# Conv phase: the residual split of the streamed weight slabs handed from VectorE to GpSimd

A Trainium2 kernel in raw Bass, reviewed for correctness before it was run.

## The reference

~~~python
import jax
import jax.numpy as jnp
from jax import lax
import numpy as np
D_MODEL = 1024
BATCH = 1
SEQ = 512
DEPTH = 2
DEC_BATCH = 8
DEC_SEQ = 4
PAST_LEN = 256
PAGE_SIZE = 128
N_MIXERS = 2
N_CONV_LAYERS = (DEPTH + N_MIXERS - 1) // N_MIXERS
N_NSA_LAYERS = DEPTH // N_MIXERS
CONV_WIDTH = 31
N_HEADS = 16
HEAD_DIM = D_MODEL // N_HEADS
KV_GROUPS = 4
GROUP_SIZE = N_HEADS // KV_GROUPS
N_BRANCH = 3
CMP_BLOCK = 32
CMP_STRIDE = 16
CMP_HIDDEN = 2 * HEAD_DIM
SEL_BLOCK = 64
N_SELECT = 16
WINDOW = 512
Q_BLOCK = 64
D_FF = 4 * D_MODEL
PLE_DIM = 256
ROPE_THETA = 10000.0
EPS = 1e-6
Q_COLS = N_HEADS * HEAD_DIM
KV_COLS = 2 * N_BRANCH * KV_GROUPS * HEAD_DIM
GATE_COLS = N_BRANCH * N_HEADS
NSA_IN_COLS = Q_COLS + KV_COLS + GATE_COLS
kernel_name = 'hybrid_conformer_nsa_decode_step'
def rmsnorm(x, g):
    xf = x.astype(jnp.float32)
    y = xf * lax.rsqrt(jnp.mean(xf * xf, axis=-1, keepdims=True) + EPS)
    return (y * g.astype(jnp.float32)).astype(x.dtype)
def rope(x, pos):
    half = x.shape[-1] // 2
    inv = ROPE_THETA ** (-jnp.arange(half, dtype=jnp.float32) / half)
    ang = pos[:, None] * inv[None, :]
    c = jnp.cos(ang)[:, None, :]
    s = jnp.sin(ang)[:, None, :]
    xf = x.astype(jnp.float32)
    x1, x2 = xf[..., :half], xf[..., half:]
    return jnp.concatenate([x1 * c - x2 * s, x2 * c + x1 * s], axis=-1).astype(x.dtype)
def masked_softmax(s, mask):
    s = jnp.where(mask, s.astype(jnp.float32), -jnp.inf)
    m = jnp.max(s, axis=-1, keepdims=True)
    m = jnp.where(jnp.isfinite(m), m, 0.0)
    e = jnp.exp(s - m)
    d = jnp.sum(e, axis=-1, keepdims=True)
    return e / jnp.where(d > 0, d, 1.0)
def conv_module(u, state, w_in, b_in, w_dw, b_dw, ln_g, ln_b, w_out, b_out):
    a = u @ w_in + b_in
    glu = a[..., :D_MODEL] * jax.nn.sigmoid(a[..., D_MODEL:])
    xin = jnp.concatenate([state.astype(glu.dtype), glu], axis=1)
    y = lax.conv_general_dilated(xin, w_dw[:, None, :], window_strides=(1,), padding='VALID',
                                 dimension_numbers=('NWC', 'WIO', 'NWC'),
                                 feature_group_count=D_MODEL) + b_dw
    yf = y.astype(jnp.float32)
    mu = jnp.mean(yf, axis=-1, keepdims=True)
    var = jnp.mean(jnp.square(yf - mu), axis=-1, keepdims=True)
    yn = (yf - mu) * lax.rsqrt(var + EPS) * ln_g.astype(jnp.float32) + ln_b.astype(jnp.float32)
    z = jax.nn.silu(yn).astype(u.dtype) @ w_out + b_out
    return z, xin[:, -(CONV_WIDTH - 1):]
def compress(x, pe, w1, w2):
    b, l, g, dh = x.shape
    n_chunk = -(-l // CMP_STRIDE)
    xp = jnp.pad(x, ((0, 0), (0, n_chunk * CMP_STRIDE - l), (0, 0), (0, 0)))
    ch = xp.reshape(b, n_chunk, CMP_STRIDE, g, dh)
    r = CMP_BLOCK // CMP_STRIDE
    n_cmp = n_chunk - r + 1
    blocks = jnp.concatenate([ch[:, o:o + n_cmp] for o in range(r)], axis=2)
    blocks = blocks + pe[:, None, :]
    flat = blocks.transpose(0, 1, 3, 2, 4).reshape(b, n_cmp, g, CMP_BLOCK * dh)
    return jax.nn.gelu(flat @ w1) @ w2
def cover_matrix(n_cmp, n_sel):
    cs = np.arange(n_cmp) * CMP_STRIDE
    ss = np.arange(n_sel) * SEL_BLOCK
    m = (cs[:, None] < ss[None, :] + SEL_BLOCK) & (cs[:, None] + CMP_BLOCK > ss[None, :])
    return jnp.asarray(m, dtype=jnp.float32)
def nsa_mixer(u, q_offset, pk_c, pv_c, pk_s, pv_s, kw_buf, vw_buf,
              w_in, b_gate, pe_k, pe_v, wk1, wk2, wv1, wv2, w_o):
    b, s, _ = u.shape
    proj = u @ w_in
    q = proj[..., :Q_COLS].reshape(b, s, N_HEADS, HEAD_DIM)
    kv = proj[..., Q_COLS:Q_COLS + KV_COLS].reshape(b, s, 2 * N_BRANCH, KV_GROUPS, HEAD_DIM)
    gates = jax.nn.sigmoid(proj[..., Q_COLS + KV_COLS:] + b_gate).reshape(b, s, KV_GROUPS, GROUP_SIZE, N_BRANCH)
    qpos = q_offset + jnp.arange(s, dtype=jnp.int32)
    fpos = qpos.astype(jnp.float32)
    q_c = q.reshape(b, s, KV_GROUPS, GROUP_SIZE, HEAD_DIM)
    q_r = rope(q, fpos).reshape(b, s, KV_GROUPS, GROUP_SIZE, HEAD_DIM)
    k_c, v_c = kv[:, :, 0], kv[:, :, 1]
    k_s, v_s = rope(kv[:, :, 2], fpos), kv[:, :, 3]
    k_w, v_w = rope(kv[:, :, 4], fpos), kv[:, :, 5]
    ck = compress(jnp.concatenate([pk_c, k_c], axis=1), pe_k, wk1, wk2)
    cv = compress(jnp.concatenate([pv_c, v_c], axis=1), pe_v, wv1, wv2)
    n_cmp = ck.shape[1]
    c_end = jnp.arange(n_cmp, dtype=jnp.int32) * CMP_STRIDE + (CMP_BLOCK - 1)
    ks_all = jnp.concatenate([pk_s, k_s], axis=1)
    vs_all = jnp.concatenate([pv_s, v_s], axis=1)
    l_k = ks_all.shape[1]
    n_sel = -(-l_k // SEL_BLOCK)
    pad = n_sel * SEL_BLOCK - l_k
    def to_sel_blocks(a):
        a = jnp.pad(a, ((0, 0), (0, pad), (0, 0), (0, 0)))
        return a.reshape(b, n_sel, SEL_BLOCK, KV_GROUPS, HEAD_DIM).transpose(0, 3, 1, 2, 4)
    ks_blk = to_sel_blocks(ks_all)
    vs_blk = to_sel_blocks(vs_all)
    cover = cover_matrix(n_cmp, n_sel)
    n_top = min(N_SELECT, n_sel)
    bidx = jnp.arange(b)[:, None, None, None]
    gidx = jnp.arange(KV_GROUPS)[None, :, None, None]
    blk = jnp.arange(n_sel, dtype=jnp.int32)
    wb = kw_buf.shape[1]
    wpad = jnp.zeros((b, WINDOW - wb, KV_GROUPS, HEAD_DIM), k_w.dtype)
    kwa = jnp.concatenate([wpad, kw_buf, k_w], axis=1)
    vwa = jnp.concatenate([wpad, vw_buf, v_w], axis=1)
    qb = Q_BLOCK if s % Q_BLOCK == 0 else s
    n_blk = s // qb
    scale = HEAD_DIM ** -0.5
    def body(xs):
        q_b, qr_b, g_b, n = xs
        start = n * qb
        qp = q_offset + start + jnp.arange(qb, dtype=jnp.int32)
        s_c = jnp.einsum('bqgrd,bngd->bqgrn', q_b, ck) * scale
        p_c = masked_softmax(s_c, (c_end[None, :] <= qp[:, None])[None, :, None, None, :])
        o_c = jnp.einsum('bqgrn,bngd->bqgrd', p_c, cv)
        imp = jnp.einsum('bqgrn,ns->bqgs', p_c, cover)
        cur = qp // SEL_BLOCK
        forced = (blk[None, :] == 0) | (blk[None, :] == cur[:, None]) | (blk[None, :] == cur[:, None] - 1)
        future = blk[None, :] > cur[:, None]
        score = jnp.where(future[None, :, None, :], -jnp.inf,
                          jnp.where(forced[None, :, None, :], jnp.inf, imp))
        _, top = lax.top_k(score, n_top)
        top = top.transpose(0, 2, 1, 3)
        kb = ks_blk[bidx, gidx, top]
        vb = vs_blk[bidx, gidx, top]
        kpos = top[..., None] * SEL_BLOCK + jnp.arange(SEL_BLOCK, dtype=jnp.int32)
        m_s = (kpos <= qp[None, None, :, None, None]).transpose(0, 2, 1, 3, 4)
        m_s = m_s.reshape(b, qb, KV_GROUPS, 1, n_top * SEL_BLOCK)
        s_s = jnp.einsum('bqgrd,bgqksd->bqgrks', qr_b, kb).reshape(b, qb, KV_GROUPS, GROUP_SIZE, n_top * SEL_BLOCK) * scale
        p_s = masked_softmax(s_s, m_s).reshape(b, qb, KV_GROUPS, GROUP_SIZE, n_top, SEL_BLOCK)
        o_s = jnp.einsum('bqgrks,bgqksd->bqgrd', p_s, vb)
        kw_b = lax.dynamic_slice_in_dim(kwa, start, WINDOW + qb, axis=1)
        vw_b = lax.dynamic_slice_in_dim(vwa, start, WINDOW + qb, axis=1)
        wpos = q_offset - WINDOW + start + jnp.arange(WINDOW + qb, dtype=jnp.int32)
        m_w = (wpos[None, :] >= 0) & (wpos[None, :] <= qp[:, None]) & (wpos[None, :] > qp[:, None] - WINDOW)
        s_w = jnp.einsum('bqgrd,bkgd->bqgrk', qr_b, kw_b) * scale
        p_w = masked_softmax(s_w, m_w[None, :, None, None, :])
        o_w = jnp.einsum('bqgrk,bkgd->bqgrd', p_w, vw_b)
        return g_b[..., 0:1] * o_c + g_b[..., 1:2] * o_s + g_b[..., 2:3] * o_w
    def to_blocks(a):
        return jnp.moveaxis(a.reshape((b, n_blk, qb) + a.shape[2:]), 1, 0)
    o = lax.map(body, (to_blocks(q_c), to_blocks(q_r), to_blocks(gates), jnp.arange(n_blk, dtype=jnp.int32)))
    o = jnp.moveaxis(o, 0, 1).reshape(b, s, Q_COLS).astype(u.dtype)
    keep = min(WINDOW, l_k)
    return o @ w_o, (k_c, v_c, k_s, v_s, kwa[:, -keep:], vwa[:, -keep:])
def gather_pages(pool, page_table):
    g = pool[page_table]
    return g.reshape(page_table.shape[0], page_table.shape[1] * pool.shape[1], pool.shape[2], pool.shape[3])
def channel_and_ple(h, p_i, g_pre, g_post, w_ff_in, w_ff_out, w_pg, w_pp):
    u = rmsnorm(h, g_pre)
    f = jnp.square(jax.nn.relu(u @ w_ff_in)) @ w_ff_out
    h = h + rmsnorm(f, g_post)
    return h + jax.nn.sigmoid(h @ w_pg) * (p_i @ w_pp)
def setup_inputs(seed: int = 0) -> dict:
    key = jax.random.key(seed)
    keys = iter(jax.random.split(key, 64))
    def nrm(shape, scale=1.0):
        return jax.random.normal(next(keys), shape, jnp.float32) * scale
    def gain(shape):
        return 1.0 + nrm(shape, 0.02)
    n_pages = PAST_LEN // PAGE_SIZE
    n_used = DEC_BATCH * n_pages
    n_pool = n_used + max(1, n_used // 4)
    wb = min(WINDOW, PAST_LEN)
    pool = (N_NSA_LAYERS, n_pool, PAGE_SIZE, KV_GROUPS, HEAD_DIM)
    win = (N_NSA_LAYERS, DEC_BATCH, wb, KV_GROUPS, HEAD_DIM)
    page_table = jax.random.permutation(next(keys), n_pool)[:n_used].reshape(DEC_BATCH, n_pages).astype(jnp.int32)
    return {
        'x_prompt': nrm((BATCH, SEQ, D_MODEL)),
        'x_sample': nrm((DEC_BATCH, DEC_SEQ, D_MODEL)),
        'state_conv': nrm((N_CONV_LAYERS, DEC_BATCH, CONV_WIDTH - 1, D_MODEL), 0.5),
        'cache_k_cmp': nrm(pool),
        'cache_v_cmp': nrm(pool),
        'cache_k_sel': nrm(pool),
        'cache_v_sel': nrm(pool),
        'state_k_win': nrm(win),
        'state_v_win': nrm(win),
        'page_table': page_table,
        'p_prompt': nrm((DEPTH, BATCH, SEQ, PLE_DIM)),
        'p_sample': nrm((DEPTH, DEC_BATCH, DEC_SEQ, PLE_DIM)),
        'norm_mix_pre': gain((DEPTH, D_MODEL)),
        'norm_mix_post': gain((DEPTH, D_MODEL)),
        'norm_ffn_pre': gain((DEPTH, D_MODEL)),
        'norm_ffn_post': gain((DEPTH, D_MODEL)),
        'conv_w_in': nrm((N_CONV_LAYERS, D_MODEL, 2 * D_MODEL), D_MODEL ** -0.5),
        'conv_b_in': nrm((N_CONV_LAYERS, 2 * D_MODEL), 0.02),
        'conv_w_dw': nrm((N_CONV_LAYERS, CONV_WIDTH, D_MODEL), CONV_WIDTH ** -0.5),
        'conv_b_dw': nrm((N_CONV_LAYERS, D_MODEL), 0.02),
        'conv_ln_g': gain((N_CONV_LAYERS, D_MODEL)),
        'conv_ln_b': nrm((N_CONV_LAYERS, D_MODEL), 0.02),
        'conv_w_out': nrm((N_CONV_LAYERS, D_MODEL, D_MODEL), D_MODEL ** -0.5),
        'conv_b_out': nrm((N_CONV_LAYERS, D_MODEL), 0.02),
        'nsa_w_in': nrm((N_NSA_LAYERS, D_MODEL, NSA_IN_COLS), D_MODEL ** -0.5),
        'nsa_b_gate': nrm((N_NSA_LAYERS, GATE_COLS), 0.02),
        'nsa_pe_k': nrm((N_NSA_LAYERS, CMP_BLOCK, HEAD_DIM), 0.5),
        'nsa_pe_v': nrm((N_NSA_LAYERS, CMP_BLOCK, HEAD_DIM), 0.5),
        'nsa_wk_c1': nrm((N_NSA_LAYERS, CMP_BLOCK * HEAD_DIM, CMP_HIDDEN), (CMP_BLOCK * HEAD_DIM) ** -0.5),
        'nsa_wk_c2': nrm((N_NSA_LAYERS, CMP_HIDDEN, HEAD_DIM), CMP_HIDDEN ** -0.5),
        'nsa_wv_c1': nrm((N_NSA_LAYERS, CMP_BLOCK * HEAD_DIM, CMP_HIDDEN), (CMP_BLOCK * HEAD_DIM) ** -0.5),
        'nsa_wv_c2': nrm((N_NSA_LAYERS, CMP_HIDDEN, HEAD_DIM), CMP_HIDDEN ** -0.5),
        'nsa_w_o': nrm((N_NSA_LAYERS, Q_COLS, D_MODEL), Q_COLS ** -0.5),
        'ffn_w_in': nrm((DEPTH, D_MODEL, D_FF), D_MODEL ** -0.5),
        'ffn_w_out': nrm((DEPTH, D_FF, D_MODEL), D_FF ** -0.5),
        'ple_w_gate': nrm((DEPTH, D_MODEL, D_MODEL), D_MODEL ** -0.5),
        'ple_w_proj': nrm((DEPTH, PLE_DIM, D_MODEL), PLE_DIM ** -0.5),
    }
def reference(x_prompt, x_sample, state_conv, cache_k_cmp, cache_v_cmp, cache_k_sel, cache_v_sel,
              state_k_win, state_v_win, page_table, p_prompt, p_sample,
              norm_mix_pre, norm_mix_post, norm_ffn_pre, norm_ffn_post,
              conv_w_in, conv_b_in, conv_w_dw, conv_b_dw, conv_ln_g, conv_ln_b, conv_w_out, conv_b_out,
              nsa_w_in, nsa_b_gate, nsa_pe_k, nsa_pe_v, nsa_wk_c1, nsa_wk_c2, nsa_wv_c1, nsa_wv_c2, nsa_w_o,
              ffn_w_in, ffn_w_out, ple_w_gate, ple_w_proj):
    past_len = page_table.shape[1] * cache_k_cmp.shape[2]
    n_p = x_prompt.shape[0]
    hp, hs = x_prompt, x_sample
    conv_p, conv_s, nsa_p, nsa_s = [], [], [], []
    for i in range(DEPTH):
        j = i // N_MIXERS
        up = rmsnorm(hp, norm_mix_pre[i])
        us = rmsnorm(hs, norm_mix_pre[i])
        if i % N_MIXERS == 0:
            cw = (conv_w_in[j], conv_b_in[j], conv_w_dw[j], conv_b_dw[j],
                  conv_ln_g[j], conv_ln_b[j], conv_w_out[j], conv_b_out[j])
            mp, st_p = conv_module(up, jnp.zeros((n_p, CONV_WIDTH - 1, D_MODEL), up.dtype), *cw)
            ms, st_s = conv_module(us, state_conv[j], *cw)
            conv_p.append(st_p)
            conv_s.append(st_s)
        else:
            nw = (nsa_w_in[j], nsa_b_gate[j], nsa_pe_k[j], nsa_pe_v[j],
                  nsa_wk_c1[j], nsa_wk_c2[j], nsa_wv_c1[j], nsa_wv_c2[j], nsa_w_o[j])
            empty = jnp.zeros((n_p, 0, KV_GROUPS, HEAD_DIM), up.dtype)
            mp, st_p = nsa_mixer(up, 0, empty, empty, empty, empty, empty, empty, *nw)
            pkc = gather_pages(cache_k_cmp[j], page_table)
            pvc = gather_pages(cache_v_cmp[j], page_table)
            pks = gather_pages(cache_k_sel[j], page_table)
            pvs = gather_pages(cache_v_sel[j], page_table)
            ms, st_s = nsa_mixer(us, past_len, pkc, pvc, pks, pvs, state_k_win[j], state_v_win[j], *nw)
            nsa_p.append(st_p)
            nsa_s.append(st_s)
        fw = (norm_ffn_pre[i], norm_ffn_post[i], ffn_w_in[i], ffn_w_out[i], ple_w_gate[i], ple_w_proj[i])
        hp = channel_and_ple(hp + rmsnorm(mp, norm_mix_post[i]), p_prompt[i], *fw)
        hs = channel_and_ple(hs + rmsnorm(ms, norm_mix_post[i]), p_sample[i], *fw)
    conv_state_p = jnp.stack(conv_p)
    conv_state_s = jnp.stack(conv_s)
    k_cmp_p = jnp.stack([st[0] for st in nsa_p])
    v_cmp_p = jnp.stack([st[1] for st in nsa_p])
    k_sel_p = jnp.stack([st[2] for st in nsa_p])
    v_sel_p = jnp.stack([st[3] for st in nsa_p])
    k_win_p = jnp.stack([st[4] for st in nsa_p])
    v_win_p = jnp.stack([st[5] for st in nsa_p])
    k_cmp_s = jnp.stack([st[0] for st in nsa_s])
    v_cmp_s = jnp.stack([st[1] for st in nsa_s])
    k_sel_s = jnp.stack([st[2] for st in nsa_s])
    v_sel_s = jnp.stack([st[3] for st in nsa_s])
    k_win_s = jnp.stack([st[4] for st in nsa_s])
    v_win_s = jnp.stack([st[5] for st in nsa_s])
    return (hp, hs, conv_state_p, k_cmp_p, v_cmp_p, k_sel_p, v_sel_p, k_win_p, v_win_p,
            conv_state_s, k_cmp_s, v_cmp_s, k_sel_s, v_sel_s, k_win_s, v_win_s)
_drawn_inputs = setup_inputs
def setup_inputs(seed=0):
    import zlib
    import numpy as np
    out = dict(_drawn_inputs(seed))
    spreads = {}
    factors = {'norm_mix_post': 3.177,
     'norm_ffn_pre': 3.463,
     'norm_ffn_post': 10.506,
     'conv_ln_g': 9.103,
     'conv_ln_b': 20.968,
     'nsa_b_gate': 22.583,
     'conv_b_out': 16.485}
    for name, (base, spread) in spreads.items():
        noise = np.random.default_rng([zlib.crc32(name.encode()), seed]).standard_normal(out[name].shape)
        drawn = base * np.exp(spread * noise) if base else spread * noise
        out[name] = jnp.asarray(drawn.astype(out[name].dtype))
    for name, factor in factors.items():
        out[name] = (out[name] * factor).astype(out[name].dtype)
    return out
~~~

## The kernel before

This version passed the check below.

Parts that the change does not touch are left out, as marked.

~~~python
from contextlib import ExitStack
import concourse.bass as bass
from concourse import mybir
F32 = mybir.dt.float32
F32R = mybir.dt.float32r
BF16 = mybir.dt.bfloat16
I32 = mybir.dt.int32
ALU = mybir.AluOpType
ACT = mybir.ActivationFunctionType
AX = mybir.AxisListType
ds = bass.ds
P = 128
D = 1024
NC = D // P
SEQ = 512
DB, DT = 8, 4
NS = DB * DT
T = SEQ + NS
HT = T // 2
NH, HD, KG = 16, 64, 4
GQ = NH // KG
PAST, PAGE = 256, 128
NPAGE = PAST // PAGE
NPOOL = 20
CW = 31
PE_TAPS = 8
LAST_TAPS = 14
FF = 4 * D
PLE = 256
CH = 128
NSLABCOL = 256
SLAB = NC * NSLABCOL
EPS = 1e-6
SCALE = HD ** -0.5
NEG = -1e30
FLOOR = -1e28
XP = CW - 1 + SEQ
XS = (CW - 1 + DT) * DB
XC = XP + XS
QT = SEQ // P
NTT = QT + 1
NCMP_P = 32
XTC = 2 * DB * 16 + 8
C_ID, C_ROT, C_COS, C_SIN = 0, 128, 256, 256 + T
C_TC = C_SIN + T
C_TS = C_TC + NTT * 32
C_HM = C_TS + NTT * 32
C_NM = C_HM + 48
C_CMS = C_NM + 4 * 32
C_CAU = C_CMS + 32
C_CMP = C_CAU + 128
C_SEL = C_CMP + QT * 32
C_ONE = C_SEL + 4 * 128
C_ALL = C_ONE + 128
V_MPRE, V_MPOST, V_FPRE, V_FPOST = 0, 16, 32, 48
V_BIN, V_BDW, V_LNG, V_LNB, V_BOUT = 64, 80, 88, 96, 104
V_ALL = 112
# ... lines 58 to 79 left out
def trunk(nc, a, o):
    ctx = ExitStack()
    with ctx:
# ... lines 83 to 100 left out
        def sem(name):
            return ctx.enter_context(nc.semaphore(name))
        raw_at = top[0]
        RAW = [sb(f"w_raw{i}", [P, SLAB]) for i in range(2)]
        wh_at = top[0]
        WH = [sb(f"w_hi{i}", [P, SLAB], F32R) for i in range(2)]
        wl_at = top[0]
        WL = [sb(f"w_lo{i}", [P, SLAB], F32R) for i in range(2)]
        R = sb("resid", [P, NC, T])
        x_at = top[0]
        XH = sb("x_hi", [P, NC, T], F32R)
        XL = sb("x_lo", [P, NC, T], F32R)
        h_at = top[0]
        HH = sb("hid_hi", [P, NC, T], F32R)
        HL = sb("hid_lo", [P, NC, T], F32R)
        f_at = top[0]
        F = sb("sub_out", [P, NC, T])
        g_at = top[0]
        G = sb("ple_proj", [P, NC, T])
        end_at = top[0]
        t_at = top[0]
        TMP = [sb(f"tmp{i}", [P, T]) for i in range(4)]
        RS = sb("rstd", [P, T])
        QV = sb("inv_var", [P, T])
        CST = sb("consts", [P, C_ALL])
        VEC = sb("vecs", [P, V_ALL])
        WDW = sb("w_dw", [P, NC, 32])
        p_at = top[0]
        PH = sb("ple_hi", [P, 2, T], F32R)
        PL = sb("ple_lo", [P, 2, T], F32R)
        IDB = sb("ident_bf", [P, P], BF16)
        CAUB = sb("causal_bf", [P, P], BF16)
        CMPB = sb("cmpmask_bf", [P, QT * 32], BF16)
        NMB = sb("newmask_bf", [P, 4 * 32], BF16)
        CMSB = sb("cmpmask_s_bf", [P, 32], BF16)
        SS5 = sb("rowstat", [P, 8])
        ID = CST[:, C_ID:C_ID + P]
        ONE = CST[:, C_ONE:C_ONE + P]
# ... lines 139 to 160 left out
        CVS = sb("cv_s", [32, 4, 256])
        GT = sb("gates_tok", [P, NTT, 48])
        GROW = sb("gates_row", [P, 4, 3])
        KNS = sb("k_newT", [P, 2, 2, 32])
        WC2 = sb("wc2", [P, 2, HD])
        PEB = sb("pe_bias", [P, 2])
        SM = sb("soft_small", [P, 2, 16])
        PGT = sb("page_table", [1, DB * NPAGE], I32)
# ... lines 169 to 177 left out
        CACHED = []
# ... lines 179 to 187 left out
        QA, QB = [None] * 3, [None] * 3
# ... lines 189 to 195 left out
        KA, KB = (KA0, KA1), (KB0, KB1)
# ... lines 197 to 213 left out
        PS = ctx.enter_context(nc.psum_tensor("ps", [P, 8, 512], F32))
# ... lines 215 to 224 left out
        S = {n: sem(n) for n in (
# ... lines 226 to 253 left out
        STAGES = [(glu_cols(a["conv_w_in"][0]), 8), (cols(a["conv_w_out"][0]), 4)]
# ... lines 255 to 270 left out
        N_SLABS = sum(n for _, n in STAGES)
        FFN_B = 4 * 16 + 8 + 8
        B_CONV, B_CONVO, B_FFN0 = 2, 18, 26
        B_Q = B_FFN0 + FFN_B
        B_KV = B_Q + 8
        B_WO = B_KV + 6 * NTT
# ... lines 277 to 280 left out
        def split_hi(act, s, par, half, before):
            act.wait_ge(w_raw[par], half * 32 + 32)
            act.wait_ge(blk_full, before)
            act.activation(WH[par][:, :], RAW[par][:, :], ACT.Copy).then_inc(w_hi, 1)
        def split_lo(dve, s, par):
            dve.wait_ge(w_hi, s + 1)
            dve.tensor_tensor(WL[par][:, :], RAW[par][:, :], WH[par][:, :].bitcast(F32), ALU.subtract)\
# ... lines 288 to 298 left out
        HALVES = (slice(0, HT), slice(HT, T))
# ... lines 300 to 316 left out
        N_DG = 4
# ... lines 318 to 337 left out
        def dve_split_ahead(dve, i, s0, h):
            split_lo(dve, i * 2 + (s0 + h + 1), (s0 + h + 1) % 2)
        def loop_pairs(eng, n, body, last=False):
            with eng.Fori(0, n // 2 - (1 if last else 0)) as i:
# ... lines 342 to 344 left out
        STAT = PS[:, 4:6, 0:HT]
# ... lines 346 to 447 left out
        PLE_S = PS[:, 6, 0:2 * NS].rearrange("p (c n) -> p c n", c=2)
        def ffn_act(act, L, l, s0, b0, nx, nr, nsq, nstd, last):
# ... lines 450 to 478 left out
            act.wait_ge(blk_free, b + 8)
            def gate(i, final):
                for h in range(2):
                    if not (final and h == 1):
                        act_split_ahead(act, i, s + 1, b + 8, h)
                    for mb in range(2):
# ... lines 485 to 488 left out
        def ffn_dve(dve, L, l, s0, b0, nx, nr, gpost, nsq, nstd, last):
            h0 = 32 * l
            L(dve.memset(F[:, :, :], 0.0))
            with dve.Fori(0, 4) as q:
# ... lines 493 to 495 left out
                for j in range(8):
                    split_lo(dve, q * 8 + (s0 + j + 1), (s0 + j + 1) % 2)
                    for mb in range(2):
                        c = 2 * (j % 4) + mb
# ... lines 500 to 520 left out
            s, b = s0 + 32, b0 + 64
            split_lo(dve, s + 1, (s + 1) % 2)
            dve.wait_ge(stores_pool, 16 * conv_states_n)
            for mb in range(NC):
                dve.wait_ge(blk_full, b + mb + 1)
                L.count[blk_free] = b + mb
                L(dve.tensor_copy(two(G[:, mb, :]), blk(mb % 2)), blk_free)
            def gate(i, final):
                for h in range(2):
                    if not (final and h == 1):
                        dve_split_ahead(dve, i, s + 1, h)
                    for mb in range(2):
# ... lines 533 to 560 left out
        N_KV_ST = 6 + 4 + 2 * DB
# ... lines 562 to 585 left out
        def nsa_sample_loads(sp, t):
            KSN, VSN, KWN, VWN = CACHED[t % 2]
# ... lines 588 to 595 left out
        N_ATT_LD = 16 * 2 * (2 * NPAGE + 2)
        SK = S_NSA + 4
# ... lines 598 to 654 left out
        def proj_dve(dve, L):
# ... lines 656 to 668 left out
            with dve.Fori(0, 3) as i:
                for h in range(2):
                    dve_split_ahead(dve, i, SK, h)
            split_lo(dve, S_CMP + 1, (S_CMP + 1) % 2)
        def proj_pool(pool, L):
            L(pool.memset(GT[:, QT, :], 0.0))
# ... lines 675 to 693 left out
        PEV = PS[:, 0, 0:32].rearrange("p (v i) -> p i v", v=2)
# ... lines 695 to 718 left out
        N_KT = 9
        GROUPS = [(kv, g) for kv in range(2) for g in range(3)]
        def group_banks(g):
            return 4 if g < 2 else 2
        def cmp_pe(pe):
# ... lines 724 to 756 left out
            for n, (kv, g) in enumerate(GROUPS):
# ... lines 758 to 768 left out
                N = 256 if g < 2 else P
# ... lines 770 to 804 left out
        def cmp_act(act, L):
# ... lines 806 to 812 left out
            for n, (kv, g) in enumerate(GROUPS):
# ... lines 814 to 826 left out
                N = 256 if g < 2 else P
# ... lines 828 to 855 left out
        def samp_pe(pe):
# ... lines 857 to 861 left out
            for t in range(4):
                pe.wait_ge(ld_att[t % 2], N_ATT_LD * (t // 2 + 1))
                KSN, VSN, KWN, VWN = CACHED[t % 2]
# ... lines 865 to 965 left out
        CK = NC
        N_S, N_T = 6 * CK, 6 * CK
        LEAD = 8
# ... lines 969 to 1118 left out
        def prompt_dve(dve, L):
# ... lines 1120 to 1212 left out
            out(CK - 1)
            split_lo(dve, S_WO, S_WO % 2)
        def prompt_pool(pool, L):
            L(pool.memset(BDK[:, :, :], 0.0))
# ... lines 1217 to 1410 left out
                m = pe.transpose(PS[:, 7, c * NS:(c + 1) * NS], XTOK[0:NS, QT, c * P:(c + 1) * P], ID[0:NS, 0:NS])
            m.then_inc(S["bank_full"], 1)
            pe.wait_ge(x_ready, NC)
            pe.wait_ge(S["xs_lo"], 1)
            pe.drain().then_inc(phase, 1)
            def states():
                pe.wait_ge(S["ld_state"], 16)
                pe.wait_ge(S["bank_free"], 2)
                for c in range(NC):
                    if c >= 4:
                        pe.wait_ge(S["st_used"], c - 3)
                    for h in range(2):
                        m = pe.transpose(PS[:, 4 + c % 4, h * 120:(h + 1) * 120], STT[:, h, c * P:(c + 1) * P], ID[0:120, 0:120])
                    m.then_inc(S["st_full"], 1)
            def pair(i):
                for h in range(2):
                    half_pair(i, h)
            def half_pair(i, h):
                for mb in range(2):
                    pe_block(pe, h, mb, i * 4 + (B_CONV + 2 * h + mb), i * 2 + (S_CONV + h), mb,
                             XH, XL, None, 0, width=P, mb_step=D)
            pe.drain().then_inc(S["diag_used"], N_DG)
            half_pair(0, 0)
            states()
            half_pair(0, 1)
            with pe.Fori(1, 4) as i:
                taps_pe(pe, i - 1)
                pair(i)
            taps_pe(pe, 3, LAST_TAPS)
            pe.wait_ge(S["conv_done"], NC)
            for h, (c0, n) in enumerate(((SEQ, CW - 1), (XP + (CW - 1) * DB, NS))):
                for half in range(2):
                    for c in range(4):
                        m = pe.transpose(PS[0:n, 4 + 2 * h + half, c * P:(c + 1) * P], XIN[:, half * 4 + c, c0:c0 + n], ID)
                    m.then_inc(S["bank_full"], 1)
            end_phase(pe, 2)
            for c in range(NC):
                m = pe_ones(pe, F[:, c, :], c == 0, c == NC - 1)
            m.then_inc(S["stat_ready"], 1)
            stat_pe(pe, 0, 1)
            pe_linear(pe, 4, S_CONVO, B_CONVO, x_ready, 8 * 1)
            end_phase(pe, 3)
            stat_pe(pe, 1, 2)
            ffn_pe(pe, 0, S_FFN0, B_FFN0, 2, 2, 3)
            end_phase(pe, 4)
            nsa_pe(pe)
            for tt in range(NTT):
                rows = P if tt < QT else NS
                for half in range(2):
                    i = 2 * tt + half
                    if i >= 4:
                        pe.wait_ge(S["y_rows"], i - 3)
                    for c in range(4):
                        m = pe.transpose(PS[0:rows, 4 + i % 4, c * P:(c + 1) * P],
                                         R[:, half * 4 + c, tt * P:tt * P + rows], ID)
                    m.then_inc(S["y_full"], 1)
        @block.scalar
        def _(act):
            L = Link(act, chain["act"])
            act.preload_act_table_set("sqrt_and_others")
            act.wait_ge(S["masks"], 1)
            for tt in range(NTT):
                act.wait_ge(ld_x[tt], 16)
                rows = P if tt < QT else NS
                L(act.activation(JNK[0:rows, :], XTOK[0:rows, tt, :], ACT.Square, accum_out=SS5[0:rows, tt:tt + 1]),
                  S["row_sq"])
            act.wait_ge(S["row_rstd"], 1)
            L(act.activation(SS5[:, 0:NTT], SS5[:, 0:NTT], ACT.Sqrt), S["row_sq"])
            split_hi(act, 0, 0, 0, B_CONV)
            act.wait_ge(S["bank_free"], 1)
            for c in range(NC):
                act.wait_ge(S["bank_full"], 3 + c)
                L(act.activation(XH[:, c, 0:SEQ], PS[:, c % 4, :], ACT.Copy, scale=vec(V_MPRE + c)), S["xh_ready"])
            act.wait_ge(S["bank_full"], 11)
            L(act.activation(TMP[0][:, 0:256], PS[:, 7, 0:256], ACT.Copy), S["row_sq"])
            act.wait_ge(S["row_rstd"], 3)
            L(act.activation(XH[:, :, SEQ:T], TMP[0][:, 0:256].rearrange("p (c n) -> p c n", c=NC), ACT.Copy), S["xs_hi"])
            split_hi(act, 1, 1, 0, 2)
            end_phase(act, 1)
            def glu_pair(i, final):
                for h in range(2):
                    b = B_CONV + 2 * h
                    act.wait_ge(S["glu_used"], i * 2 + (h + 1))
                    c = i * 2 + h
                    act.wait_ge(blk_full, i * 4 + (b + 1))
                    act.activation(two(TMP[2 * h][:, :]), blk(0), ACT.Identity,
                                   bias=VEC[:, ds(c + V_BIN, 1)]).then_inc(blk_free, 1)
                    act.wait_ge(blk_full, i * 4 + (b + 2))
                    act.activation(two(TMP[2 * h + 1][:, :]), blk(1), ACT.Sigmoid,
                                   bias=VEC[:, ds(c + V_BIN + NC, 1)]).then_inc(blk_free, 1)
                    if not (final and h):
                        split_hi(act, i * 2 + (2 + h), h, i + 1, i * 4 + (b + 2))
            glu_pair(0, False)
            with act.Fori(1, 3) as i:
                diags_act(act, i - 1)
                glu_pair(i, False)
            diags_act(act, 2)
            glu_pair(3, True)
            diags_act(act, 3, LAST_TAPS)
            act.wait_ge(S["bank_full"], 15)
            for h, n in enumerate((CW - 1, NS)):
                for half in range(2):
                    L(act.activation(CST_OUT[0:n, h, half * 512:(half + 1) * 512], PS[0:n, 4 + 2 * h + half, :], ACT.Copy),
                      S["cs_rows"])
            end_phase(act, 2)
            act.wait_ge(S["mean_ready"], 1)
            for c in range(NC):
                act.wait_ge(S["mean_ready"], 1 + c)
                if c >= 2:
                    act.wait_ge(S["sq_used"], c - 1)
                L(act.activation(TMP[c % 2][:, :], F[:, c, :], ACT.Square), S["sq_ready"], wait=False)
            std_act(act, L, S["stat_used"], 2)
            for c in range(NC):
                act.wait_ge(S["silu_ready"], c + 1)
                L(act.activation(TMP[c % 2][:, :], TMP[c % 2][:, :], ACT.Silu, scale=vec(V_LNG + c), bias=vec(V_LNB + c)))
                L(act.activation(XH[:, c, :], TMP[c % 2][:, :], ACT.Copy), S["xh_ready"], wait=False)
            with act.Fori(0, 2) as i:
                for h in range(2):
                    act_split_ahead(act, i, S_CONVO, B_CONVO, h)
                    for mb in range(2):
                        c = i * 4 + (2 * h + mb)
                        act.wait_ge(blk_full, i * 4 + (B_CONVO + 2 * h + mb + 1))
                        act.activation(F[:, ds(c, 1), :].rearrange("p o (h n) -> p (o h) n", h=2), blk(mb), ACT.Identity,
                                       bias=VEC[:, ds(c + V_BOUT, 1)]).then_inc(blk_free, 1)
            end_phase(act, 3)
            stat_act(act, L, F, 1)
            std_act(act, L, S["stat_used"], 3)
            residual_act(act, L, V_FPRE, 0, 2, True, 0)
            ffn_act(act, L, 0, S_FFN0, B_FFN0, 2, 1, 2, 2, False)
            end_phase(act, 4)
            nsa_act(act, L)
            for i in range(2 * NTT):
                rows = P if i // 2 < QT else NS
                act.wait_ge(S["y_full"], i + 1)
                L(act.activation(YTOK[0:rows, i // 2, (i % 2) * 512:(i % 2) * 512 + 512], PS[0:rows, 4 + i % 4, :], ACT.Copy),
                  S["y_rows"])
        @block.vector
        def _(dve):
            L = Link(dve, chain["dve"])
            L(dve.memset(SS5[:, :], 1.0), S["masks"])
            for tt in range(QT):
                for h in range(2):
                    dve.wait_ge(S["x_rows"], 2 * tt + h + 1)
                    L(dve.tensor_copy(R[:, 4 * h:4 * h + 4, tt * P:(tt + 1) * P],
                                      PS[:, 2 * (tt % 2) + h, :].rearrange("p (c n) -> p c n", c=4)), S["r_rows"], wait=False)
            dve.wait_ge(S["x_rows"], 2 * QT + 1)
            L(dve.tensor_copy(R[:, :, SEQ:T], PS[:, 6, 0:256].rearrange("p (c n) -> p c n", c=NC)), S["r_rows"], wait=False)
            dve.wait_ge(S["row_sq"], NTT)
            L(dve.tensor_scalar(SS5[:, 0:NTT], SS5[:, 0:NTT], 1.0 / D, EPS, ALU.mult, ALU.add), S["row_rstd"])
            dve.wait_ge(S["row_sq"], NTT + 1)
            L(dve.reciprocal(SS5[:, 0:NTT], SS5[:, 0:NTT]), S["row_rstd"])
            for tt in range(NTT):
                rows = P if tt < QT else NS
                L(dve.tensor_scalar(XTOK[0:rows, tt, :], XTOK[0:rows, tt, :], SS5[0:rows, tt:tt + 1], None, ALU.mult), S["x_scaled"],
                  wait=False)
            dve.wait_ge(S["bank_full"], 1)
            L(dve.tensor_copy(VEC[:, :], PS[:, 4, 0:V_ALL]), S["bank_free"])
            dve.wait_ge(S["bank_full"], 2)
            L(dve.tensor_copy(WDW[:, :, 0:CW], PS[:, 5, 0:256].rearrange("p (c j) -> p c j", j=32)[:, :, 0:CW]), S["bank_free"],
              wait=False)
            for c in range(NC):
                dve.wait_ge(S["xh_ready"], c + 1)
                L(dve.scalar_tensor_tensor(XL[:, c, 0:SEQ], PS[:, c % 4, :], vec(V_MPRE + c), XH[:, c, 0:SEQ].bitcast(F32),
                                           ALU.mult, ALU.subtract), x_ready, wait=False)
            dve.wait_ge(S["row_sq"], NTT + 2)
            tv = TMP[0][:, 0:256].rearrange("p (c n) -> p c n", c=NC)
            L(dve.tensor_tensor(tv, tv, VEC[:, V_MPRE:V_MPRE + NC].rearrange("p (c o) -> p c o", o=1).broadcast_to([P, NC, NS]),
                                ALU.mult), S["row_rstd"])
            dve.wait_ge(S["xs_hi"], 1)
            L(dve.tensor_tensor(XL[:, :, SEQ:T], tv, XH[:, :, SEQ:T].bitcast(F32), ALU.subtract), S["xs_lo"], wait=False)
            dve.wait_ge(S["ld_const"], 16)
            L(dve.tensor_copy(IDB[:, :], CST[:, C_ID:C_ID + P]), S["masks"])
            L(dve.tensor_copy(CAUB[:, :], CST[:, C_CAU:C_CAU + P]), S["masks"])
            L(dve.tensor_copy(CMPB[:, :], CST[:, C_CMP:C_CMP + QT * 32]), S["masks"])
            L(dve.tensor_copy(NMB[:, :], CST[:, C_NM:C_NM + 128]), S["masks"])
            L(dve.tensor_copy(CMSB[:, :], CST[:, C_CMS:C_CMS + 32]), S["masks"])
            for c in range(NC):
                dve.wait_ge(S["st_full"], c + 1)
                L(dve.tensor_copy(XIN[:, c, XP:XP + 240].rearrange("p (j b) -> p b j", b=DB),
                                  PS[:, 4 + c % 4, 0:240].rearrange("p (b j) -> p b j", b=DB)), S["st_used"], wait=False)
            dve.drain().then_inc(S["glu_used"], 2)
            L.count[S["glu_used"]] = 2
            dve.drain().then_inc(S["tap_used"], 2)
            L.count[S["tap_used"]] = 2
            end_phase(dve, 1)
            split_lo(dve, 1, 1)
            def windows(x):
                x = x[:, XP:XC]
                return bass.AP(x.tensor, x.offset, [x.ap[0], [1, NS], [DB, CW]])
            def conv_pair(i, final):
                dve.wait_ge(blk_free, i * 4 + (B_CONV + 4))
                xin, y = [], []
                for h in range(2):
                    ta, tg = TMP[2 * h], TMP[2 * h + 1]
                    xin.append(XIN[:, ds(i * 2 + h, 1), :].rearrange("p o n -> p (o n)"))
                    y.append(F[:, ds(i * 2 + h, 1), :].rearrange("p o n -> p (o n)"))
                    L(dve.tensor_tensor(xin[h][:, CW - 1:XP], ta[:, 0:SEQ], tg[:, 0:SEQ], ALU.mult), wait=False)
                    L(dve.tensor_tensor(xin[h][:, XP + 240:XC].rearrange("p (t b) -> p b t", b=DB),
                                        ta[:, SEQ:T].rearrange("p (b t) -> p b t", b=DB),
                                        tg[:, SEQ:T].rearrange("p (b t) -> p b t", b=DB), ALU.mult), S["glu_used"])
                for h in range(1 if final else 2):
                    split_lo(dve, i * 2 + (2 + h), h)
                before, prod, taps = {}, {}, LAST_TAPS if final else PE_TAPS
                for j in range(taps, CW):
                    for h in range(2):
                        c = i * 2 + h
                        w = WDW[:, ds(c, 1), j:j + 1].rearrange("p o n -> p (o n)")
                        out, x = y[h][:, 0:SEQ], xin[h][:, j:j + SEQ]
                        if j == taps:
                            ins = dve.tensor_scalar(out, x, w, VEC[:, ds(c + V_BDW, 1)], ALU.mult, ALU.add)
                        else:
                            L.need(before[h])
                            ins = dve.scalar_tensor_tensor(out, x, w, out, ALU.mult, ALU.add)
                        L(ins, wait=False)
                        before[h] = L.last()
                for h in range(2):
                    p = PRD[:, h, :].rearrange("p (n j) -> p n j", j=CW)
                    w = WDW[:, ds(i * 2 + h, 1), 0:CW].broadcast_to([P, NS, CW])
                    L(dve.tensor_tensor(p, windows(xin[h]), w, ALU.mult), wait=False)
                    prod[h] = L.last()
                for h in range(2):
                    p, s = PRD[:, h, :].rearrange("p (n j) -> p n j", j=CW), y[h][:, SEQ:T].rearrange("p (b t) -> p t b", b=DB)
                    L.need(prod[h])
                    L(dve.tensor_reduce(s, p.rearrange("p (t b) j -> p t b j", b=DB), AX.X, ALU.add), wait=False)
                    prod[h] = L.last()
                for h in range(2):
                    L.need(prod[h])
                    L(dve.tensor_scalar(y[h][:, SEQ:T], y[h][:, SEQ:T], VEC[:, ds(i * 2 + h + V_BDW, 1)], None, ALU.add), wait=False)
                for h in range(2):
                    dve.wait_ge(S["tap_full"], i * 2 + (h + 1))
                    L.need(before[h])
                    L(dve.tensor_tensor(y[h][:, 0:SEQ], y[h][:, 0:SEQ], PS[:, 4 + 2 * h, :], ALU.add), S["tap_used"], wait=False)
                dve.drain().then_inc(S["conv_done"], 2)
            with dve.Fori(0, 3) as i:
                L.loop(i, dve_chain=2 + 2 * (CW - PE_TAPS) + 6, glu_used=2, tap_used=2)
                conv_pair(i, False)
            L.end(3)
            conv_pair(3, True)
            end_phase(dve, 2)
            dve.wait_ge(S["stat_ready"], 1)
            L(dve.tensor_scalar(two(TMP[3][:, :]), STAT, 1.0 / D, None, ALU.mult), S["stat_used"])
            for c in range(NC):
                L(dve.tensor_tensor(F[:, c, :], F[:, c, :], TMP[3][:, :], ALU.subtract), S["mean_ready"], wait=False)
            rstd_dve(dve, L, 0, 0)
            for c in range(NC + 1):
                if 2 <= c < NC:
                    dve.wait_ge(x_ready, NC + c - 1)
                if c < NC:
                    L(dve.tensor_tensor(TMP[c % 2][:, :], F[:, c, :], RS[:, :], ALU.mult), S["silu_ready"], wait=False)
                if c:
                    dve.wait_ge(S["xh_ready"], NC + c)
                    L(dve.tensor_tensor(XL[:, c - 1, :], TMP[(c - 1) % 2][:, :], XH[:, c - 1, :].bitcast(F32),
                                        ALU.subtract), x_ready, wait=False)
            with dve.Fori(0, 2) as i:
                for h in range(2):
                    dve_split_ahead(dve, i, S_CONVO, h)
            end_phase(dve, 3)
            rstd_dve(dve, L, 1, 1)
            residual_dve(dve, L, V_MPOST, V_FPRE, 0, 2)
            ffn_dve(dve, L, 0, S_FFN0, B_FFN0, 2, 1, V_FPOST, 2, 2, False)
            end_phase(dve, 4)
            nsa_dve(dve, L)
        @block.gpsimd
        def _(pool):
            L = Link(pool, chain["pool"])
            L(pool.memset(XIN[:, :, 0:CW - 1], 0.0))
            pool.drain().then_inc(blk_free, 2)
            pool.wait_ge(w_raw[0], 32)
            split_lo(pool, 0, 0)
            end_phase(pool, 1)
            end_phase(pool, 2)
            end_phase(pool, 3)
            load_p(pool, 0)
            conv_states(pool)
            residual_pool(pool, L, 0)
            end_phase(pool, 4)
            nsa_pool(pool, L)
_INS = ["x_prompt", "x_sample", "state_conv", "cache_k_cmp", "cache_v_cmp", "cache_k_sel", "cache_v_sel",
        "state_k_win", "state_v_win", "page_table", "p_prompt", "p_sample",
        "norm_mix_pre", "norm_mix_post", "norm_ffn_pre", "norm_ffn_post",
        "conv_w_in", "conv_b_in", "conv_w_dw", "conv_b_dw", "conv_ln_g", "conv_ln_b", "conv_w_out", "conv_b_out",
        "nsa_w_in", "nsa_b_gate", "nsa_pe_k", "nsa_pe_v", "nsa_wk_c1", "nsa_wk_c2", "nsa_wv_c1", "nsa_wv_c2",
        "nsa_w_o", "ffn_w_in", "ffn_w_out", "ple_w_gate", "ple_w_proj"]
_OUTS = [("y_prompt", (1, 512, 1024)), ("y_sample", (8, 4, 1024)), ("conv_state_p", (1, 1, 30, 1024)),
         ("k_cmp_p", (1, 1, 512, 4, 64)), ("v_cmp_p", (1, 1, 512, 4, 64)), ("k_sel_p", (1, 1, 512, 4, 64)),
         ("v_sel_p", (1, 1, 512, 4, 64)), ("k_win_p", (1, 1, 512, 4, 64)), ("v_win_p", (1, 1, 512, 4, 64)),
         ("conv_state_s", (1, 8, 30, 1024)), ("k_cmp_s", (1, 8, 4, 4, 64)), ("v_cmp_s", (1, 8, 4, 4, 64)),
         ("k_sel_s", (1, 8, 4, 4, 64)), ("v_sel_s", (1, 8, 4, 4, 64)), ("k_win_s", (1, 8, 260, 4, 64)),
         ("v_win_s", (1, 8, 260, 4, 64))]
def _consts():
    import numpy as np
    c = np.zeros((P, C_ALL), np.float32)
    r = np.arange(P)
    c[:, C_ID:C_ID + P] = np.eye(P)
    for m in range(P):
        d = m % HD
        if d < 32:
            c[m + 32, C_ROT + m] = -1.0
        else:
            c[m - 32, C_ROT + m] = 1.0
    pos = np.concatenate([np.arange(SEQ), np.tile(PAST + np.arange(DT), DB)]).astype(np.float32)
    inv = np.float32(10000.0) ** (-np.arange(32, dtype=np.float32) / np.float32(32))
    ang = pos[:, None] * inv[None, :].astype(np.float32)
    cos, sin = np.cos(ang), np.sin(ang)
    c[:, C_COS:C_COS + T] = cos[:, r % 32].T
    c[:, C_SIN:C_SIN + T] = sin[:, r % 32].T
    for t in range(NTT):
        n = P if t < QT else NS
        c[:n, C_TC + t * 32:C_TC + t * 32 + 32] = cos[t * P:t * P + n]
        c[:n, C_TS + t * 32:C_TS + t * 32 + 32] = sin[t * P:t * P + n]
    bb, gp, g2, hh, tt = r // 64, r // 32 % 2, r // 16 % 2, r // 4 % 4, r % 4
    head = (gp * 2 + g2) * GQ + hh
    for b in range(3):
        c[r, C_HM + head * 3 + b] = 1.0
    for t in range(4):
        col = np.arange(32)
        ok = (col[None, :] // 4 == 2 * t + bb[:, None]) & (col[None, :] % 4 <= tt[:, None])
        c[:, C_NM + t * 32:C_NM + t * 32 + 32] = np.where(ok, 0.0, NEG)
        c[(2 * t + bb) * 4 + tt, C_SEL + t * P + r] = 1.0
    col = np.arange(32)
    c[:, C_CMS:C_CMS + 32] = np.where((col[None, :] // 16 == bb[:, None]) & (col[None, :] % 16 < 15), 0.0, NEG)
    c[:, C_CAU:C_CAU + P] = np.where(r[None, :] <= r[:, None], 0.0, NEG)
    for t in range(QT):
        c[:, C_CMP + t * 32:C_CMP + t * 32 + 32] = np.where(16 * col[None, :] + 31 <= t * P + r[:, None], 0.0, NEG)
    c[:, C_ONE:C_ONE + P] = 1.0
    return c
def kernel(**inputs):
    import numpy as np
    import concourse.bacc as bacc
    from concourse.bass_utils import run_bass_kernel_spmd
    nc = bacc.Bacc("TRN2", target_bir_lowering=False, num_devices=1)
    arrays, args, outs = {}, {}, {}
    for name in _INS:
        v = np.ascontiguousarray(inputs[name])
        arrays["in_" + name] = v
        args[name] = nc.dram_tensor("in_" + name, v.shape, mybir.dt.from_np(v.dtype), kind="ExternalInput").ap()
    arrays["in_consts"] = _consts()
    args["consts"] = nc.dram_tensor("in_consts", (P, C_ALL), F32, kind="ExternalInput").ap()
    for name, shape in _OUTS:
        outs[name] = nc.dram_tensor("out_" + name, shape, F32, kind="ExternalOutput").ap()
    trunk(nc, args, outs)
    r = run_bass_kernel_spmd(nc, [arrays], core_ids=[0])
    return tuple(r.results[0]["out_" + name] for name, _ in _OUTS)
~~~

## The change

The depthwise-convolution phase keeps VectorE busy with GLU products and taps, while GpSimd sits idle between its first two phase barriers. The change takes the low-part split of weight slabs 2 to 8 out of `conv_pair` and runs it on GpSimd, paced by the same `w_hi` count. VectorE is then free for the taps. PE can receive its next weights as soon as ScalarE has produced the high part, without waiting for a whole pair's GLU.

~~~diff
--- before.py
+++ after.py
@@ -1607,10 +1607,8 @@
                     L(dve.tensor_tensor(xin[h][:, CW - 1:XP], ta[:, 0:SEQ], tg[:, 0:SEQ], ALU.mult), wait=False)
                     L(dve.tensor_tensor(xin[h][:, XP + 240:XC].rearrange("p (t b) -> p b t", b=DB),
                                         ta[:, SEQ:T].rearrange("p (b t) -> p b t", b=DB),
                                         tg[:, SEQ:T].rearrange("p (b t) -> p b t", b=DB), ALU.mult), S["glu_used"])
-                for h in range(1 if final else 2):
-                    split_lo(dve, i * 2 + (2 + h), h)
                 before, prod, taps = {}, {}, LAST_TAPS if final else PE_TAPS
                 for j in range(taps, CW):
                     for h in range(2):
                         c = i * 2 + h
@@ -1677,8 +1675,10 @@
             pool.drain().then_inc(blk_free, 2)
             pool.wait_ge(w_raw[0], 32)
             split_lo(pool, 0, 0)
             end_phase(pool, 1)
+            for s in range(2, NC + 1):
+                split_lo(pool, s, s % 2)
             end_phase(pool, 2)
             end_phase(pool, 3)
             load_p(pool, 0)
             conv_states(pool)
~~~

## The check

The check is the build for the chip, then a run in the instruction-level simulator with its race detector on. The run must end, and the outputs must be finite and agree with the reference within bounds. The ways it can end:

A. it passes
B. a data race: two accesses to the same memory (SBUF, PSUM or DRAM) that nothing orders, a PSUM bank conflict among them
C. a semaphore race: a wait that different increments can meet, or an increment or clear that is not ordered with a wait and can change what the wait sees
D. deadlock or hang: instructions wait on each other for ever, whether the build finds the cycle, the simulator stops, or the run times out
E. NaN or inf turns up in an output or on the way
F. wrong values: finite, but they differ from the reference by more than the check allows
G. a read of memory that was never written or still holds another tile's data, or an access out of bounds
H. the build refuses the kernel: no space, an operand or instruction that the hardware rules do not allow, or a check of the builder such as low-precision accumulation
I. the chip stops the program with an error

## The review, before the run

**Slab count and parity.** The old loop split `i * 2 + (2 + h)` with parity `h`. That gives slabs 2..7 for i = 0..2 and slab 8 in the final call. `range(2, NC + 1)` with `s % 2` gives the same seven slabs and parities. Nothing is skipped or doubled, so the total of low-split increments is unchanged.

**WL reuse.** GpSimd's write of `WL[s % 2]` must follow PE's reads of slab s-2. ScalarE's `split_hi` waits for `blk_full` at `i*4 + (b+2)`, the last block of that slab, before it raises `w_hi`. `split_lo` waits for `w_hi >= s + 1`. The chain PE, ScalarE, GpSimd is complete. Safe.

**Operands on GpSimd.** The same instruction already ran there as `split_lo(pool, 0, 0)`. All operands are in SBUF, with the same shapes and dtypes. Safe.

**VectorE without the splits.** The splits do not go through `L`, so `dve_chain=2 + 2 * (CW - PE_TAPS) + 6` still holds. The second GLU product of each `h` goes through `L` with its default wait on `glu_used`. The taps therefore still see finished `xin`.

**Deadlock.** GpSimd had nothing between barriers 1 and 2. `w_hi` reaches 9 before `end_phase(act, 2)`, because the final `glu_pair` still splits slab 8. No cycle is visible.

**Handover at the end of the phase.** GpSimd's slab 8 precedes `end_phase(pool, 2)`. VectorE's slab 9 (`dve_split_ahead` from `S_CONVO`) follows `end_phase(dve, 3 - 1)`, i.e. barrier 2. Ordered.

**Handover at the start of the phase, the least trusted place.** `split_lo(dve, 1, 1)` stays on VectorE after `end_phase(dve, 1)`. GpSimd's slab 2 follows `end_phase(pool, 1)`. Both come after the same barrier, so the question is whether anything orders slab 1's increment before slab 2's. The tail of `split_lo` is not shown. Since `w_hi` is one counter compared with `s + 1`, the low-split count is taken to be one counter too.

GpSimd's slab 2 needs `w_hi >= 3`. ScalarE raises that in `glu_pair(0)` at h = 0, after these waits:
- `glu_used >= 1`, already 2 from a VectorE drain before barrier 1;
- `blk_full >= 4`, which PE reaches with `half_pair(0, 0)` on slab 0 alone;
- `w_raw[0] >= 64`, the load of slab 2, which presumably needs only slab 0's split.

None of these involves VectorE's slab 1. PE first needs slab 1 in `half_pair(0, 1)`, which is later.

From a count of 1, either VectorE's slab 1 or GpSimd's slab 2 can take the counter to 2. PE's wait for 2 before reading `WL[1]` can be met by the wrong one. A loader waiting for 2 before overwriting `RAW[1]` with slab 3 would have the same problem. In the old code slab 0 (GpSimd) was separated from slab 1 (VectorE) by barrier 1, and slabs 1 to 8 were in VectorE program order, so the count named the slab.

**Will timing hide it?** VectorE's split is a 2048-element fp32 `tensor_tensor`. The Trainium skill's VectorE page measures that at about 2.3 µs. PE must first run two blocks of slab 0, and GpSimd then needs about 4.5 µs by the GPSIMD page. The simulated order is very likely the intended one, so values would come out right. A race detector judges ordering rather than luck, and here two engines increment one counter unordered while a wait counts on one of them.

It would pass if the low-split counter were kept per parity, or if the loader waited for slab pairs. The single `w_hi` and the `s + 1` style speak against the first. The report could also take the form of a data race on `WL[1]` or `RAW[1]`, but the ambiguous wait is the root.

**Numerics.** The subtraction is the same. No new uninitialised reads or bounds issues.

Chances: A 0.16, B 0.09, C 0.69, D 0.02, E 0.01, F 0.01, G 0.01, H 0.01, I 0.00.

Forecast: C

## The result

The version failed with a semaphore race.

~~~text
SemaphoreRace: Pool (I-14390) increments semaphore 103:w_lo from 2 to 3 and is not ordered after SP (I-14713)'s wait for it >= 2, which can be met by DVE (I-11765) (incremented it to 2) and also by this update: on hardware the wait may pass after either.
~~~

## The repair

A later version passed the same check. Against the failing version:

~~~diff
--- before.py
+++ after.py
@@ -1670,18 +1670,19 @@
             nsa_dve(dve, L)
         @block.gpsimd
         def _(pool):
             L = Link(pool, chain["pool"])
             L(pool.memset(XIN[:, :, 0:CW - 1], 0.0))
             pool.drain().then_inc(blk_free, 2)
             pool.wait_ge(w_raw[0], 32)
             split_lo(pool, 0, 0)
             end_phase(pool, 1)
+            pool.wait_ge(w_lo, 2)
             for s in range(2, NC + 1):
                 split_lo(pool, s, s % 2)
             end_phase(pool, 2)
             end_phase(pool, 3)
             load_p(pool, 0)
             conv_states(pool)
             residual_pool(pool, L, 0)
             end_phase(pool, 4)
             nsa_pool(pool, L)
~~~

## Why

**The lines.** `split_lo(pool, 0, 0)` runs on GpSimd before `end_phase(pool, 1)` and brings the low-split count to 1. After the first phase barrier, `split_lo(dve, 1, 1)` stays on VectorE. The change adds on GpSimd, right after `end_phase(pool, 1)`:

`for s in range(2, NC + 1):` / `split_lo(pool, s, s % 2)`

All of these raise one semaphore, which the message calls `103:w_lo`. The count says how many slabs are split, not which. It names a slab only if the increments come in slab order.

**Before the change.** Slab 0 was kept ahead of slab 1 by the barrier. Slabs 1 to 8 were all split by VectorE in program order, so a count of 2 meant slabs 0 and 1.

**After the change.** Slabs 1 and 2 are on different engines, both behind the same barrier. The order of events is:

1. VectorE's slab 1 needs `w_hi >= 2`. ScalarE issues `split_hi(act, 1, 1, 0, 2)` before `end_phase(act, 1)`, so this split waits for nothing that comes after the barrier, and in the run it took the count from 1 to 2.
2. GpSimd's slab 2 needs `w_hi >= 3`. ScalarE raises that in `glu_pair(0, False)` at h = 0. The visible waits are `glu_used >= 1` (set to 2 before the barrier), `blk_full >= 4` (the two blocks of `half_pair(0, 0)`, from slab 0) and `w_raw[0] >= 64`. None of them names VectorE's slab 1.
3. SP waits for `w_lo >= 2`.

In the simulated run VectorE came first: the message has DVE incrementing to 2 and Pool "from 2 to 3". By the counts above those are slab 1 and slab 2. No wait in the lines shown makes Pool's slab 2 come after it, however. If it came first, it would take the count from 1 to 2 and SP's wait would pass with slab 1 still unsplit. This is why the message says the wait "can be met by" DVE "and also by this update".

**The repair.** One line is added: `pool.wait_ge(w_lo, 2)` before the loop. Only slab 0 and slab 1 can bring the count to 2 before that wait, because Pool's own further increments follow it in program order and VectorE's next split comes after barrier 2. Every Pool increment of the loop now starts from a count that already contains VectorE's slab 1. Any wait for 2 therefore means that slabs 0 and 1 are done, on SP or on any other engine.

This cures the fault and does more than silence the check. It does not order Pool's increment after SP's wait. It removes the other half of the complaint, that Pool's update could satisfy the wait, and the passing run shows that this is enough for the check. It adds no cycle: in the lines shown, `split_lo(dve, 1, 1)` waits only for a `w_hi` count whose source was issued before the barrier, and the repaired version passed. The loop itself is unchanged.

**Not settled.** The SP loader and the tail of `split_lo` are among the lines left out. The wait for 2 presumably guards refilling `RAW[1]` with slab 3. PE's wait before using slab 1 probably had the same ambiguity, but the message names only SP's. Whether the offload saves time, with or without the added wait, is not shown.

## On a chip

It could do harm: if GpSimd finished slab 2 before VectorE had read slab 1, SP could pass its wait and, presumably, load slab 3 over `RAW[1]`, leaving wrong low parts in `WL[1]` and finite wrong values. The Trainium skill's architecture overview says engines run in parallel and synchronise only through semaphores, and the code orders these two splits by none. In the simulated run VectorE came first, and GpSimd must also wait for two PE blocks, so the bad order looks rare; no chip run is shown.

## The review in hindsight

The forecast was right. The deciding step was to list the waits in front of GpSimd's slab 2 (`glu_used`, `blk_full >= 4`, `w_raw[0] >= 64`) and find none that involves VectorE's slab 1, though for the load behind `w_raw[0]` this was presumed. The review then said that "either VectorE's slab 1 or GpSimd's slab 2 can take the counter to 2". It also kept the likely timing apart from the ordering. The message bears that out: the run had the intended order and was still refused.

The review took the single counter from the style of `w_hi`, marked it as taken, and the message confirms it. It put PE's wait first and the loader's second; the tool reported one on SP, presumably the loader's.

One small slip is real: it cites VectorE's barrier as `end_phase(dve, 3 - 1)`, which is not in the code. The line is `end_phase(dve, 2)`, and the conclusion drawn from it stands.

## What to carry to other kernels

When work that increments a shared counting semaphore moves to another engine, find at each handover, there and back, the last increment on the one engine and the first on the other, and name the wait that orders them. A common barrier in front of both does not. If nothing orders them, the count no longer names the item, and a run in the intended order can still be reported. Here, making the new engine wait, before its first increment, for the count that includes the old engine's last increment before the handover was enough to pass the check.
